# A change to a kernel

A Trainium2 kernel in raw Bass. Each change is traced through the code before it is run; then its result is given, and at the end why.

## The inputs

From the reference program:

~~~python
D_MODEL = 1024
BATCH = 1
SEQ = 512
DEPTH = 2
CHUNK = 64
ROPE_THETA = 10000.0
EPS = 1e-6
NEG = -1e30
N_BRANCH = 3
A_HEADS = 8
A_KV_HEADS = 2
A_HEAD_DIM = 64
A_WINDOW = 128
A_WIN_CHUNKS = A_WINDOW // CHUNK
A_WIDTH = A_HEADS * A_HEAD_DIM
A_KV_WIDTH = A_KV_HEADS * A_HEAD_DIM
B_HEADS = 4
B_KEY_DIM = 64
B_VAL_DIM = 128
B_GATE_RANK = 16
B_GATE_TAU = 16.0
B_KW = B_HEADS * B_KEY_DIM
B_WIDTH = B_HEADS * B_VAL_DIM
C_HEADS = 8
C_Q_RANK = 256
C_KV_RANK = 128
C_NOPE = 64
C_ROPE = 32
C_V = 64
C_WIDTH = C_HEADS * C_V
Q_BLOCK = 128
IN_SIZES = (
    A_WIDTH, A_KV_WIDTH, A_KV_WIDTH, A_WIDTH,
    B_KW, B_KW, B_WIDTH, B_GATE_RANK, B_WIDTH,
    C_Q_RANK, C_KV_RANK, C_ROPE, C_WIDTH,
    N_BRANCH * D_MODEL,
)
IN_WIDTH = sum(IN_SIZES)
kernel_name = "hybrid_swa_gla_mla_gated_merge"
_drawn_inputs = setup_inputs
def setup_inputs(seed: int = 0) -> dict:
    key = jax.random.key(seed)
    ks = jax.random.split(key, 18)
    f32 = jnp.float32
    def nrm(k, shape, scale):
        return jax.random.normal(k, shape, f32) * scale
    return {
        "x": nrm(ks[0], (BATCH, SEQ, D_MODEL), 1.0),
        "norm_g": 1.0 + nrm(ks[1], (DEPTH, D_MODEL), 0.02),
        "w_in": nrm(ks[2], (DEPTH, D_MODEL, IN_WIDTH), D_MODEL ** -0.5),
        "a_sinks": nrm(ks[3], (DEPTH, A_HEADS), 0.5),
        "w_oa": nrm(ks[4], (DEPTH, A_WIDTH, D_MODEL), A_WIDTH ** -0.5),
        "w_alpha": nrm(ks[5], (DEPTH, B_GATE_RANK, B_KW), B_GATE_RANK ** -0.5),
        "b_alpha": nrm(ks[6], (DEPTH, B_KW), 0.1),
        "b_head_g": 1.0 + nrm(ks[7], (DEPTH, B_VAL_DIM), 0.02),
        "w_ob": nrm(ks[8], (DEPTH, B_WIDTH, D_MODEL), B_WIDTH ** -0.5),
        "cq_g": 1.0 + nrm(ks[9], (DEPTH, C_Q_RANK), 0.02),
        "w_uq": nrm(ks[10], (DEPTH, C_Q_RANK, C_HEADS * (C_NOPE + C_ROPE)), C_Q_RANK ** -0.5),
        "ckv_g": 1.0 + nrm(ks[11], (DEPTH, C_KV_RANK), 0.02),
        "w_ukv": nrm(ks[12], (DEPTH, C_KV_RANK, C_HEADS * (C_NOPE + C_V)), C_KV_RANK ** -0.5),
        "w_oc": nrm(ks[13], (DEPTH, C_WIDTH, D_MODEL), C_WIDTH ** -0.5),
        "w_out": nrm(ks[14], (DEPTH, D_MODEL, D_MODEL), D_MODEL ** -0.5),
        "final_g": 1.0 + nrm(ks[15], (D_MODEL,), 0.02),
    }
def setup_inputs(seed=0):
    import zlib
    import numpy as np
    out = dict(_drawn_inputs(seed))
    spreads = {}
    factors = {'norm_g': 2.807,
     'a_sinks': 64.0,
     'b_alpha': 2.679,
     'b_head_g': 6.168,
     'cq_g': 8.0,
     'ckv_g': 8.0,
     'final_g': 8.214}
    for name, (base, spread) in spreads.items():
        noise = np.random.default_rng([zlib.crc32(name.encode()), seed]).standard_normal(out[name].shape)
        drawn = base * np.exp(spread * noise) if base else spread * noise
        out[name] = __import__('jax').numpy.asarray(drawn.astype(out[name].dtype))
    for name, factor in factors.items():
        out[name] = (out[name] * factor).astype(out[name].dtype)
    return out
~~~

## The kernel

This version passes the check below. Parts that the changes do not touch are left out, as marked.

~~~python
from contextlib import ExitStack
import numpy as np
import concourse.bass as bass
from concourse import mybir
F32 = mybir.dt.float32
F32R = mybir.dt.float32r
ALU = mybir.AluOpType
ACT = mybir.ActivationFunctionType
AX_X = mybir.AxisListType.X
DEPTH, D, S, CHUNK, P = 2, 1024, 512, 64, 128
EPS, NEG = 1e-6, -1e30
KT = D // P
TT = S // P
NC = S // CHUNK
A_HEADS, A_KV, A_DH = 8, 2, 64
GROUP = A_HEADS // A_KV
B_HEADS, B_DK, B_DV, B_RANK, B_TAU = 4, 64, 128, 16, 16.0
C_HEADS, C_QR, C_KVR, C_NOPE, C_ROPE, C_V = 8, 256, 128, 64, 32, 64
C_DH = C_NOPE + C_ROPE
A_SCALE, C_SCALE = A_DH ** -0.5, C_DH ** -0.5
BR = 512 // P
PX, PY = 0, 1
PQA = 2
PN1 = 6
PQB = 10
PCQ, PCKV = 12, 14
PN2 = 15
PG = [19, 35, 54]
PM = [23, 39, 58]
PO = [31, 50, 66]
PUKV, PUQ = 47, 48
PW = 70
PIECES = 78
RAW, HL = 3, 3
def outputs_of(p):
    if PN1 <= p < PN1 + 4 or PN2 <= p < PN2 + 4:
        return 0
    if any(o <= p < o + 4 for o in PO):
        return 2
    return {PUKV: 8, PUQ: 3, PUQ + 1: 3}.get(p, 1)
def first_output(p):
    return sum(outputs_of(q) for q in range(p))
def signals_before(p):
    return sum(max(outputs_of(q), 1) for q in range(p))
def make_schedule():
    todo = [("split_x", 0)]
    def piece(*ps):
        for p in ps:
            for q in range(4):
                todo.append(("quarter", 4 * p + q))
    def step(*names):
        for name, i in names:
            todo.append((name, i))
    piece(PX, PY)
    step(("rms", 0))
    piece(PQA)
    step(("rstd_nat", 0))
    piece(PQA + 1, PQA + 2)
    step(("gla_gate", 0))
# ... lines 60 to 87 left out
    def quarters(n):
        for _ in range(min(n, len(fill))):
            q = fill.pop(0)
            todo.append(("quarter", q))
            if q in silus:
                todo.append(("silu", silus[q]))
# ... lines 94 to 129 left out
SCHEDULE = make_schedule()
AUX = [s for s in SCHEDULE if s[0] in ("rms", "rstd_nat", "gla_gate", "gla_decay", "gla_end", "latent",
                                       "gla_norm", "turn_y")]
G_X, G_BH, G_CQ, G_CKV, SINKS = 0, 8, 9, 11, 12
PARAMS = 20
ONES, IDENT, LATER, MEMBER = 0, 128, 256, 384
CONSTS = 386
class Signal:
    def __init__(self, ctx, nc, name, per_layer, before=0):
        self.sem = ctx.enter_context(nc.semaphore(name))
        self.per_layer, self.before = per_layer, before
    def at(self, layer, n):
        assert n > 0 or self.before > 0, "a wait on a register's value needs it above zero"
        return layer * self.per_layer + (self.before + max(n, 0))
def build_hybrid_trunk(nc, x_t, pieces, params, alpha, tables, consts, final_g, out_t, k_rope_dram, q_rope_dram):
    with ExitStack() as ctx:
        def sb(name, shape, dt=F32):
            return ctx.enter_context(nc.sbuf_tensor(name, shape, dt))
        def sig(name, per_layer, before=0):
            return Signal(ctx, nc, name, per_layer, before)
        xt = sb("xt", [P, KT, S])
        act_hi = sb("act_hi", [P, KT, S], F32R)
        act_lo = sb("act_lo", [P, KT, S], F32R)
        raw = sb("raw", [P, RAW, 1024])
        w_hi = sb("w_hi", [P, HL, 1024], F32R)
        w_lo = sb("w_lo", [P, HL, 1024], F32R)
        gates = sb("gates", [P, 12, S])
# ... lines 157 to 164 left out
        rstd = sb("rstd", [P, S])
# ... lines 166 to 169 left out
        par_all = sb("par_all", [P, DEPTH, PARAMS])
        par = sb("par", [P, PARAMS])
        alpha_all = sb("alpha_all", [P, DEPTH, B_HEADS * B_DK])
        w_alpha = sb("w_alpha", [P, B_HEADS * B_DK])
        fin_g = sb("fin_g", [P, KT])
# ... lines 175 to 198 left out
        sq = [merged[:, 0, :], merged[:, 1, :]]
        sq_sum, ln_ms, ab1, second = merged[:, 2, :], merged[:, 3, :], merged[:, 4, :], merged[:, 5, :]
# ... lines 201 to 209 left out
        ring = [ctx.enter_context(nc.psum_tensor(f"ring{i}", [P, S], F32)) for i in range(3)]
        nat = [ctx.enter_context(nc.psum_tensor(f"nat{i}", [P, S], F32)) for i in range(4)]
        aux = ctx.enter_context(nc.psum_tensor("aux", [P, S], F32))
        turn_bank, o_bank = nat[2], nat[3]
        raw_loaded = [sig(f"raw_loaded{i}", 16 * PIECES // RAW) for i in range(RAW)]
        setup_loaded = sig("setup_loaded", 0)
        eps_set = sig("eps_set", 0)
        hi_split, lo_split = sig("hi_split", PIECES), sig("lo_split", PIECES)
        proj_done = sig("proj_done", signals_before(PIECES), 1)
        proj_free = sig("proj_free", first_output(PIECES), 1)
        par_set = sig("par_set", 2)
        x_hi, x_lo, x_sq, x_acc = sig("x_hi", KT), sig("x_lo", KT), sig("x_sq", KT), sig("x_acc", KT)
        aux_ready, aux_free = sig("aux_ready", len(AUX)), sig("aux_free", len(AUX), 1)
        n_norms = 3 + B_HEADS
        log_set, rough_set, newton = sig("log_set", n_norms), sig("rough_set", n_norms), sig("newton", 2 * n_norms)
        rstd_set = sig("rstd_set", 1)
# ... lines 226 to 249 left out
        sink_neg = sig("sink_neg", 1)
        merged_set = sig("merged_set", 2 * KT)
        merge_hi, merge_lo = sig("merge_hi", KT), sig("merge_lo", KT)
        out_scaled, out_sent = sig("out_scaled", 0), sig("out_sent", 0)
        def gate_index(p):
            for b in range(3):
                if PG[b] <= p < PG[b] + 4:
                    return b, p - PG[b]
                if PM[b] <= p < PM[b] + 8:
                    return b, 4 + p - PM[b]
            return None
        def attention_of(step):
            if step < TT * A_KV:
                return "a", step // A_KV, step % A_KV, step // A_KV
            c = step - TT * A_KV
            return "c", c // C_HEADS, c % C_HEADS, TT + c // C_HEADS
        block = ctx.enter_context(nc.Block())
        @block.sync
        def _(sp):
            for i in range(RAW):
                sp.dma_start(raw[:, i, :], pieces[i]).then_inc(raw_loaded[i].sem, 16)
            with sp.Fori(1, DEPTH * PIECES // RAW) as group:
                for i in range(RAW):
                    sp.wait_ge(lo_split.sem, group * RAW + (i - RAW + 1))
                    sp.dma_start(raw[:, i, :], pieces[group * RAW + i]).then_inc(raw_loaded[i].sem, 16)
            for j in range(KT):
                sp.wait_ge(out_scaled.sem, j + 1)
                sp.dma_start(out_t[:, j, :], gates[:, j, :]).then_inc(out_sent.sem, 16)
            sp.wait_ge(out_sent.sem, 16 * KT)
        @block.gpsimd
        def _(pool):
            with pool.Fori(0, DEPTH * PIECES // RAW) as group:
                for i in range(RAW):
                    pool.wait_ge(hi_split.sem, group * RAW + (i + 1))
                    nc.gpsimd.tensor_tensor(w_lo[:, i, :], raw[:, i, :], w_hi[:, i, :].bitcast(F32),
                                            ALU.subtract).then_inc(lo_split.sem, 1)
        @block.tensor
        def _(pe):
            def project(layer, quarter):
# ... lines 289 to 291 left out
                if part == 0:
                    pe.wait_ge(lo_split.sem, lo_split.at(layer, p + 1))
                natural = PN1 <= p < PN1 + 4 or PN2 <= p < PN2 + 4
                n_out = outputs_of(p)
# ... lines 296 to 307 left out
                for n in range(lo, hi):
# ... lines 309 to 347 left out
                    if p == PX:
                        pe.wait_ge(x_lo.sem, x_lo.at(layer, k + 1))
                    elif p == PW:
                        pe.wait_ge(merge_lo.sem, merge_lo.at(layer, k + 1))
# ... lines 352 to 356 left out
                        mm = pe.matmul(dst, stationary, moving, start=start and i == 0, stop=stop and i == 2)
                    if done:
                        mm.then_inc(proj_done.sem, 1)
            def aux_bank(layer, u):
                pe.wait_ge(aux_free.sem, aux_free.at(layer, u))
            pe.wait_ge(setup_loaded.sem, 16 * 7)
            pe.sem_inc(proj_done.sem, 1)
            with pe.Fori(0, DEPTH) as layer:
                u = 0
                for name, i in SCHEDULE:
                    if name == "quarter":
                        project(layer, i)
                        continue
                    if (name, i) == ("rms", 0):
                        aux_bank(layer, u)
                        pe.wait_ge(x_acc.sem, x_acc.at(layer, KT))
                        mm = pe.matmul(aux[:, :], ones, sq_sum, start=True, stop=True)
                    elif name == "rstd_nat":
                        aux_bank(layer, u)
                        pe.wait_ge(rstd_set.sem, rstd_set.at(layer, 1))
                        for t in range(TT):
                            mm = pe.transpose(aux[:, t * P:(t + 1) * P], rstd[:, t * P:(t + 1) * P], ident)
# ... lines 379 to 403 left out
                    elif name == "gla_state":
                        ready, n = (nat_free, 8) if i < 2 else (state_set, 4 * (i - 1))
                        value = pe.snap(ready.at(layer, n))
                        pe.lower_val(value)
                        pe.wait_ge(setup_loaded.sem, 16 * 7)
                        pe.wait_ge(ready.sem, value)
                        bank = nat[i % 2]
                        for c in range(2):
                            rows = slice(CHUNK * c, CHUNK * (c + 1))
                            bank = nat[2 * (i % 2) + c]
                            for h in range(B_HEADS):
                                half = slice(64 * (h % 2), 64 * (h % 2) + 64)
                                col = (h // 2) * P
                                mm = pe.matmul(bank[half, col:col + P], k_dec[rows, i, h * B_DK:(h + 1) * B_DK],
                                               v_b[rows, i, h * B_DV:(h + 1) * B_DV], start=True, stop=True)
                        mm.then_inc(state_in.sem, 1)
                    elif name == "gla_read":
                        if i == 0:
                            pe.wait_ge(state_set.sem, state_set.at(layer, 2 * NC))
                        half = slice(64 * (i % 2), 64 * (i % 2) + 64)
                        for c in range(NC):
                            cs = slice(CHUNK * c, CHUNK * (c + 1))
                            mm = pe.matmul(nat[i][:, cs], state[half, c, i // 2, :], q_b[half, i // 2, cs],
                                           start=True, stop=True)
                        mm.then_inc(read_done.sem, 1)
                    elif name == "gla_norm":
                        aux_bank(layer, u)
                        pe.wait_ge(read_sq.sem, read_sq.at(layer, i + 1))
                        mm = pe.matmul(aux[:, :], ones, o_sq[i % 2], start=True, stop=True)
                    elif name == "score_a":
                        qt, g = divmod(i, A_KV)
                        ready, n = (read_norm, B_HEADS) if i < 2 else (exp_done, i - 1)
                        value = pe.snap(ready.at(layer, n))
                        pe.lower_val(value)
                        pe.wait_ge(setup_loaded.sem, 16 * 7)
                        pe.wait_ge(ready.sem, value)
                        bank = nat[i % 2]
                        for hh in range(GROUP):
                            h = g * GROUP + hh
                            for c in range(2):
                                q0 = qt * P + c * CHUNK
                                k0, skip = (q0 - CHUNK, 0) if q0 else (0, CHUNK)
                                mm = pe.matmul(bank[c * 64:c * 64 + 64, hh * P + skip:(hh + 1) * P],
                                               q_a[:, h, q0:q0 + CHUNK],
                                               k_a[:, g, k0:q0 + CHUNK], start=True, stop=True)
                        mm.then_inc(scores_done.sem, 1)
                    elif name == "score_c":
                        qt, h = divmod(i, C_HEADS)
# ... lines 452 to 468 left out
                    elif name in ("value_a", "value_c"):
# ... lines 470 to 485 left out
                        else:
                            for b in range(qt + 1):
                                mm = pe.matmul(o_bank[:, h * C_V:(h + 1) * C_V], pt[:, b * P:(b + 1) * P],
                                               v_c[:, b, h * C_V:(h + 1) * C_V], start=b == 0, stop=b == qt)
                        mm.then_inc(value_done.sem, 1)
                    elif name == "turn_y":
                        aux_bank(layer, u)
# ... lines 493 to 495 left out
                    if (name, i) in AUX:
                        mm.then_inc(aux_ready.sem, 1)
                        u += 1
            pe.wait_ge(x_acc.sem, x_acc.at(DEPTH, KT))
            pe.wait_ge(aux_free.sem, aux_free.at(DEPTH, 0))
            pe.matmul(aux[:, :], ones, sq_sum, start=True, stop=True).then_inc(aux_ready.sem, 1)
        @block.scalar
        def _(act):
            def split_hi(layer, p):
                i = p % RAW
                act.wait_ge(raw_loaded[i].sem, raw_loaded[i].at(layer, 16 * (p // RAW + 1)))
                act.wait_ge(proj_done.sem, proj_done.at(layer, signals_before(p - HL + 1) if p >= HL else 0))
                nc.scalar.activation(w_hi[:, p % HL, :], raw[:, i, :], ACT.Copy).then_inc(hi_split.sem, 1)
            def rms_of(layer, u, place, dst, n, tmp):
                act.wait_ge(aux_ready.sem, aux_ready.at(layer, u + 1))
                nc.scalar.activation(tmp, aux[:, :], ACT.Ln, scale=1.0 / n, bias=eps[:, 0:1]).then_inc(log_set.sem, 1)
                act.wait_ge(log_set.sem, log_set.at(layer, place + 1))
                nc.scalar.activation(dst, tmp, ACT.Exp, scale=-0.5).then_inc(rough_set.sem, 1)
            def squares(layer):
                for j in range(KT):
                    if j >= 2:
                        act.wait_ge(x_acc.sem, x_acc.at(layer, j - 1))
                    nc.scalar.activation(sq[j % 2], xt[:, j, :], ACT.Square).then_inc(x_sq.sem, 1)
            act.dma_start(par_all[:, :, :], params).then_inc(setup_loaded.sem, 16)
            for j in range(2):
                half = slice(j * KT // 2, (j + 1) * KT // 2)
                act.dma_start(xt[:, half, :], x_t[:, half, :]).then_inc(setup_loaded.sem, 16)
            act.dma_start(con[:, :], consts).then_inc(setup_loaded.sem, 16)
            act.dma_start(alpha_all[96:96 + B_RANK + 1, :, :], alpha).then_inc(setup_loaded.sem, 16)
            act.dma_start(rope[:, :, :], tables).then_inc(setup_loaded.sem, 16)
            act.dma_start(fin_g[:, :], final_g).then_inc(setup_loaded.sem, 16)
            act.wait_ge(eps_set.sem, 1)
            act.wait_ge(setup_loaded.sem, 16 * 7)
            with act.Fori(0, DEPTH) as layer:
                u = 0
                for name, i in SCHEDULE:
                    if name == "split_x":
                        act.wait_ge(proj_free.sem, proj_free.at(layer, 0))
                        nc.scalar.activation(par[:, :], par_all[:, bass.ds(layer, 1), :].rearrange("p a n -> p (a n)"),
                                             ACT.Copy).then_inc(par_set.sem, 1)
                        nc.scalar.activation(w_alpha[96:96 + B_RANK + 1, :],
                                             alpha_all[96:96 + B_RANK + 1, bass.ds(layer, 1), :].rearrange(
                                                 "p a n -> p (a n)"), ACT.Copy).then_inc(par_set.sem, 1)
                        split_hi(layer, 0)
                        act.wait_ge(par_set.sem, par_set.at(layer, 1))
                        for j in range(KT):
                            nc.scalar.activation(act_hi[:, j, :], xt[:, j, :], ACT.Copy,
                                                 scale=par[:, G_X + j:G_X + j + 1]).then_inc(x_hi.sem, 1)
                            if j < HL - 1:
                                split_hi(layer, j + 1)
                        squares(layer)
                    elif name == "quarter" and i % 4 == 3:
                        p = i // 4
                        if p + HL < PIECES:
                            split_hi(layer, p + HL)
                        g = gate_index(p)
                        if g is not None:
                            b, j = g
                            act.wait_ge(proj_free.sem, proj_free.at(layer, first_output(p) + 1))
                            nc.scalar.activation(gates[:, j if j >= 4 else 8 + j, :], gates[:, j, :],
                                                 ACT.Tanh).then_inc(gate_tanh.sem, 1)
                        if p in (PCQ, PCQ + 1, PCKV):
                            n = p - PCQ
                            act.wait_ge(proj_free.sem, proj_free.at(layer, first_output(p) + 1))
                            if n == 2:
                                act.wait_ge(lat_acc.sem, lat_acc.at(layer, 1))
                            elif n == 0:
                                act.wait_ge(x_acc.sem, x_acc.at(layer, KT))
                            nc.scalar.activation(sq[n % 2], latent[:, n, :], ACT.Square).then_inc(lat_sq.sem, 1)
                        if p >= PO[2] and p < PO[2] + 4:
                            for o in range(2):
                                j = 2 * (p - PO[2]) + o
                                act.wait_ge(merged_set.sem, merged_set.at(layer, KT + j + 1))
                                nc.scalar.activation(act_hi[:, j, :], merged[:, j, :], ACT.Copy,
                                                     scale=0.5).then_inc(merge_hi.sem, 1)
                        if p == PUKV:
                            act.wait_ge(k_rope_saved.sem, k_rope_saved.at(layer, 32))
                            act.wait_ge(read_done.sem, read_done.at(layer, B_HEADS))
                            act.dma_start(k_c[C_NOPE:C_DH, :, :],
                                          k_rope_dram.unsqueeze(1).broadcast_to([C_ROPE, C_HEADS, S])
                                          ).then_inc(k_rope_placed.sem, 16)
                        if p == PUQ:
                            act.wait_ge(rope_out.sem, rope_out.at(layer, 24))
                            for half in range(2):
                                act.dma_start(q_rope_dram[half], work[:, 2 * half, :]).then_inc(q_rope_saved.sem, 16)
                            act.wait_ge(q_rope_saved.sem, q_rope_saved.at(layer, 32))
                            for half in range(2):
# ... lines 583 to 650 left out
                    elif name == "turn":
# ... lines 652 to 656 left out
                        nc.scalar.activation(prob_t[i % 2][:, 0:n], turn_bank[:, 0:n],
                                             ACT.Copy).then_inc(turn_out.sem, 1)
                    elif name == "turn_y":
                        act.wait_ge(y_pre_set.sem, y_pre_set.at(layer, BR + i + 1))
                        if i % TT == 0:
                            act.wait_ge(proj_done.sem, proj_done.at(layer, signals_before(PO[i // TT] + 4)))
                        ts = slice((i % TT) * P, (i % TT + 1) * P)
                        nc.scalar.activation(y_hi[:, :, ts], y_pre[:, :].rearrange("p (f n) -> p f n", f=BR),
                                             ACT.Copy).then_inc(y_hi_set.sem, 1)
                    if (name, i) in AUX:
                        u += 1
            act.wait_ge(proj_free.sem, proj_free.at(DEPTH, 0))
            squares(DEPTH)
            rms_of(DEPTH, 0, 0, rstd[:, :], D, ln_ms)
        @block.vector
        def _(dve):
            def add_squares(layer):
                for j in range(KT):
                    dve.wait_ge(x_sq.sem, x_sq.at(layer, j + 1))
                    if j == 0:
                        nc.vector.tensor_copy(sq_sum, sq[0]).then_inc(x_acc.sem, 1)
                    else:
                        dve.wait_ge(x_acc.sem, x_acc.at(layer, j))
                        nc.vector.tensor_tensor(sq_sum, sq_sum, sq[j % 2], ALU.add).then_inc(x_acc.sem, 1)
            def refine(layer, u, place, y, n):
                dve.wait_ge(rough_set.sem, rough_set.at(layer, place + 1))
                nc.vector.tensor_tensor(y_nat[:, :], y, y, ALU.mult).then_inc(newton.sem, 1)
                dve.wait_ge(newton.sem, newton.at(layer, 2 * place + 1))
                nc.vector.scalar_tensor_tensor(y_nat[:, :], aux[:, :], n * EPS, y_nat[:, :], ALU.add,
                                               ALU.mult).then_inc(aux_free.sem, 1)
                dve.wait_ge(aux_free.sem, aux_free.at(layer, u + 1))
                nc.vector.tensor_scalar(y_nat[:, :], y_nat[:, :], -0.5 / n, 1.5, ALU.mult,
                                        ALU.add).then_inc(newton.sem, 1)
                dve.wait_ge(newton.sem, newton.at(layer, 2 * place + 2))
                return nc.vector.tensor_tensor(y, y_nat[:, :], y, ALU.mult)
            def rotary_products(layer, before, first, second_half, cos, sin, rows, last_reader=None):
                if before:
                    dve.wait_ge(rope_out.sem, rope_out.at(layer, before))
                ops = [(0, first, cos), (1, second_half, sin), (2, second_half, cos), (3, first, sin)]
                for n, (slot, half, table) in enumerate(ops):
                    last = nc.vector.tensor_tensor(work[rows, slot, :], half, table, ALU.mult)
                    last.then_inc(rope_prod.sem, 1)
            def evacuated(layer, p, n=1):
                dve.wait_ge(proj_done.sem, proj_done.at(layer, signals_before(p) + n))
            nc.vector.memset(eps[:, :], EPS).then_inc(eps_set.sem, 1)
            dve.wait_ge(setup_loaded.sem, 16 * 7)
            for free in (proj_free, aux_free, y_nat_set):
                dve.sem_inc(free.sem, 1)
            with dve.Fori(0, DEPTH) as layer:
                u = 0
                for name, i in SCHEDULE:
                    if name == "split_x":
                        for j in range(KT):
                            dve.wait_ge(x_hi.sem, x_hi.at(layer, j + 1))
                            nc.vector.scalar_tensor_tensor(act_lo[:, j, :], xt[:, j, :], par[:, G_X + j:G_X + j + 1],
                                                           act_hi[:, j, :].bitcast(F32), ALU.mult,
                                                           ALU.subtract).then_inc(x_lo.sem, 1)
                        add_squares(layer)
                        nc.vector.tensor_scalar(neg_sink[:, :], par[:, SINKS:SINKS + A_HEADS], -1.0, None,
                                                ALU.mult).then_inc(sink_neg.sem, 1)
                        nc.vector.memset(ab1[96:128, :], 1.0).then_inc(ones_row.sem, 1)
                        nc.vector.memset(v_as[0:64, 0, :], 0.0).then_inc(v_cleared.sem, 1)
                    elif name == "rms":
                        refine(layer, u, 0, rstd[:, :], D).then_inc(rstd_set.sem, 1)
                        dve.wait_ge(rstd_set.sem, rstd_set.at(layer, 1))
                        nc.vector.tensor_tensor(cos_r, rope[:, 0, :], rstd[:, :], ALU.mult).then_inc(rope_scaled.sem, 1)
                        nc.vector.tensor_tensor(sin_r, rope[:, 1, :], rstd[:, :], ALU.mult).then_inc(rope_scaled.sem, 1)
                        dve.wait_ge(rope_scaled.sem, rope_scaled.at(layer, 2))
                        evacuated(layer, PY)
                        rx, ry = ring[first_output(PX) % 3], ring[first_output(PY) % 3]
                        rotary_products(layer, 0, rx[0:64, :], ry[0:64, :], cos_r[0:64, :], sin_r[0:64, :], slice(0, 64))
                        dve.wait_ge(ones_row.sem, ones_row.at(layer, 1))
                        nc.vector.tensor_tensor(ab1[64:112, :], rx[64:112, :], rstd[64:112, :],
                                                ALU.mult).then_inc(proj_free.sem, 1)
                        nc.vector.tensor_tensor(second[64:80, :], ry[64:80, :], rstd[64:80, :],
                                                ALU.mult).then_inc(proj_free.sem, 1)
                        dve.wait_ge(proj_free.sem, proj_free.at(layer, 2))
                        for g in range(A_KV):
                            rows = slice(32 * g, 32 * g + 32)
# ... lines 736 to 869 left out
                    elif name == "quarter" and i % 4 == 3:
# ... lines 871 to 955 left out
                        elif p in (PUQ, PUQ + 1):
# ... lines 957 to 970 left out
                            for o in ((2,) if p == PUQ else (0, 1, 2)):
# ... lines 972 to 974 left out
                                nc.vector.tensor_copy(q_c[0:64, h, :], r[0:64, :])
                                nc.vector.tensor_copy(q_c[0:64, h + 1, :], r[64:128, :]).then_inc(proj_free.sem, 1)
                        elif p >= PW:
                            evacuated(layer, p)
                            nc.vector.tensor_tensor(xt[:, p - PW, :], xt[:, p - PW, :], res,
                                                    ALU.add).then_inc(proj_free.sem, 1)
                    if (name, i) in AUX:
                        u += 1
            add_squares(DEPTH)
            refine(DEPTH, 0, 0, rstd[:, :], D).then_inc(rstd_set.sem, 1)
            dve.wait_ge(rstd_set.sem, rstd_set.at(DEPTH, 1))
            for j in range(KT):
                nc.vector.scalar_tensor_tensor(gates[:, j, :], xt[:, j, :], fin_g[:, j:j + 1], rstd[:, :], ALU.mult,
                                               ALU.mult).then_inc(out_scaled.sem, 1)
def pack_pieces(w_in, w_oa, w_ob, w_oc, w_uq, w_ukv, w_out):
    off = dict(zip(("qa", "ka", "va", "ga", "qb", "kb", "vb", "ab", "gb", "cq", "ckv", "kr", "gc", "mg"),
                   np.cumsum([0, 512, 128, 128, 512, 256, 256, 512, 16, 512, 256, 128, 32, 512])))
    out = np.zeros((DEPTH, PIECES, P, 1024), w_in.dtype)
    def put(layer, p, w, cols, tiles=None):
        w = w[:, cols].reshape(-1, P, len(cols))
        w = w if tiles is None else w[tiles]
        out[layer, p, :, :w.shape[0] * w.shape[2]] = w.transpose(1, 0, 2).reshape(P, -1)
    for l in range(DEPTH):
        w = w_in[l]
        for p, half in ((PX, 0), (PY, 1)):
            ka = [off["ka"] + 64 * g + 32 * half + r for g in range(A_KV) for r in range(32)]
            kr = [off["kr"] + 16 * half + r for r in range(16)]
            tile = out[l, p].reshape(P, KT, P)
            src = w.reshape(KT, P, -1).transpose(1, 0, 2)
            tile[:, :, 0:64] = src[:, :, ka]
            tile[:, :, 64:80] = src[:, :, kr]
            if half == 0:
                tile[:, :, 96:112] = src[:, :, off["ab"]:off["ab"] + B_RANK]
        for n in range(2):
            for half in range(2):
                put(l, PQA + 2 * n + half, w, [off["qa"] + 64 * (4 * n + h) + 32 * half + r
                                               for h in range(4) for r in range(32)])
        for n in range(4):
            put(l, PN1 + n, w, [*range(off["kb"], off["kb"] + 256), *range(off["va"], off["va"] + 128)],
                slice(2 * n, 2 * n + 2))
            put(l, PN2 + n, w, list(range(off["vb"], off["vb"] + 512)), slice(2 * n, 2 * n + 2))
        for n in range(2):
            put(l, PQB + n, w, list(range(off["qb"] + P * n, off["qb"] + P * n + P)))
            put(l, PCQ + n, w, list(range(off["cq"] + P * n, off["cq"] + P * n + P)))
        put(l, PCKV, w, list(range(off["ckv"], off["ckv"] + P)))
        for b, (gate, branch, wo) in enumerate((("gb", 1, w_ob), ("ga", 0, w_oa), ("gc", 2, w_oc))):
            for n in range(4):
                put(l, PG[b] + n, w, list(range(off[gate] + P * n, off[gate] + P * n + P)))
                put(l, PO[b] + n, wo[l], list(range(256 * n, 256 * n + 256)))
            for n in range(8):
                c = off["mg"] + D * branch + P * n
                put(l, PM[b] + n, w, list(range(c, c + P)))
        kv = C_NOPE + C_V
        put(l, PUKV, w_ukv[l], [kv * h + C_NOPE + r for h in range(C_HEADS) for r in range(C_V)]
            and [kv * h + r for h in range(C_HEADS) for r in range(C_NOPE)]
            + [kv * h + C_NOPE + r for h in range(C_HEADS) for r in range(C_V)])
        first = [C_DH * h + C_NOPE + r for h in range(C_HEADS) for r in range(16)]
        nope = [C_DH * h + r for h in range(C_HEADS) for r in range(C_NOPE)]
        put(l, PUQ, w_uq[l], first + [c + 16 for c in first] + nope[0:P])
        put(l, PUQ + 1, w_uq[l], nope[P:])
        for n in range(KT):
            put(l, PW + n, w_out[l], list(range(P * n, P * n + P)))
    return out.reshape(DEPTH * PIECES, P, 1024)
def rotary_tables():
    out = np.zeros((P, 4, S), np.float32)
    pos = np.arange(S, dtype=np.float32)
    for n, dim in enumerate((A_DH, C_ROPE)):
        inv = (10000.0 ** (-np.arange(0, dim, 2) / dim)).astype(np.float32)
        ang = (inv[:, None] * pos[None, :]).astype(np.float32)
        reps = P // len(inv)
        out[:, 2 * n] = np.tile(np.cos(ang), (reps, 1))
        out[:, 2 * n + 1] = np.tile(np.sin(ang), (reps, 1))
    return out
def constant_table():
    t = np.arange(P)
    same = t[:, None] // CHUNK == t[None, :] // CHUNK
    out = np.zeros((P, CONSTS), np.float32)
    out[:, ONES:ONES + P] = 1.0
    out[:, IDENT:IDENT + P] = np.eye(P)
    out[:, LATER:LATER + P] = (same & (t[:, None] > t[None, :])) / B_TAU
    out[:, MEMBER:MEMBER + 2] = (t[:, None] // CHUNK == np.arange(2)[None, :]) / B_TAU
    return out
def kernel(x, norm_g, w_in, a_sinks, w_oa, w_alpha, b_alpha, b_head_g, w_ob, cq_g, w_uq, ckv_g, w_ukv, w_oc, w_out,
# ... lines 1058 to 1063 left out
    params = np.zeros((P, DEPTH, PARAMS), x.dtype)
# ... lines 1065 to 1080 left out
    aps = [nc.dram_tensor(name, a.shape, mybir.dt.from_np(a.dtype), kind="ExternalInput").ap()
           for name, a in arrays.items()]
    out_t = nc.dram_tensor("out_t", (P, KT, S), F32, kind="ExternalOutput").ap()
    k_rope_dram = nc.dram_tensor("k_rope_dram", (C_ROPE, S), F32, kind="Internal").ap()
    q_rope_dram = nc.dram_tensor("q_rope_dram", (2, P, S), F32, kind="Internal").ap()
# ... lines 1086 to 1090 left out
~~~

## The check

Each version is built for the chip and then run in the instruction-level simulator with its race detector on. The run must end, and the outputs must be finite and agree with the reference within bounds. A version can fail by a data race, a semaphore race, a deadlock, NaN or inf, wrong values, a read of memory that it has not written, or a refusal by the build. The simulator fills memory that was never written with NaN and refuses most reads of bytes that still belong to an earlier tile.

## Change 1, to the kernel above

~~~diff
--- before.py
+++ after.py
@@ -51,8 +51,10 @@
     def step(*names):
         for name, i in names:
             todo.append((name, i))
-    piece(PX, PY)
+    piece(PX)
     step(("rms", 0))
+    piece(PY)
+    step(("rope_k", 0))
     piece(PQA)
     step(("rstd_nat", 0))
     piece(PQA + 1, PQA + 2)
@@ -140,7 +142,7 @@
         self.per_layer, self.before = per_layer, before
     def at(self, layer, n):
         assert n > 0 or self.before > 0, "a wait on a register's value needs it above zero"
-        return layer * self.per_layer + (self.before + max(n, 0))
+        return layer * self.per_layer + (self.before + max(n, 1 - self.before))
 def build_hybrid_trunk(nc, x_t, pieces, params, alpha, tables, consts, final_g, out_t, k_rope_dram, q_rope_dram):
     with ExitStack() as ctx:
         def sb(name, shape, dt=F32):
@@ -212,13 +214,16 @@
         aux = ctx.enter_context(nc.psum_tensor("aux", [P, S], F32))
         turn_bank, o_bank = nat[2], nat[3]
         raw_loaded = [sig(f"raw_loaded{i}", 16 * PIECES // RAW) for i in range(RAW)]
-        setup_loaded = sig("setup_loaded", 0)
+        par_loaded, setup_loaded = sig("par_loaded", 0), sig("setup_loaded", 0)
+        x_loaded = [sig(f"x_loaded{i}", 0) for i in range(KT // 2)]
         eps_set = sig("eps_set", 0)
         hi_split, lo_split = sig("hi_split", PIECES), sig("lo_split", PIECES)
-        proj_done = sig("proj_done", signals_before(PIECES), 1)
-        proj_free = sig("proj_free", first_output(PIECES), 1)
+        proj_done = sig("proj_done", signals_before(PIECES), HL + 1)
+        proj_free = sig("proj_free", first_output(PIECES), KT)
         par_set = sig("par_set", 2)
-        x_hi, x_lo, x_sq, x_acc = sig("x_hi", KT), sig("x_lo", KT), sig("x_sq", KT), sig("x_acc", KT)
+        x_hi, x_lo = sig("x_hi", KT), sig("x_lo", KT)
+        x_sq, x_acc, pool_sq = sig("x_sq", KT), sig("x_acc", KT, KT - 1), sig("pool_sq", 0)
+        act_used = sig("act_used", 3, 3)
         aux_ready, aux_free = sig("aux_ready", len(AUX)), sig("aux_free", len(AUX), 1)
         n_norms = 3 + B_HEADS
         log_set, rough_set, newton = sig("log_set", n_norms), sig("rough_set", n_norms), sig("newton", 2 * n_norms)
@@ -250,7 +255,9 @@
         sink_neg = sig("sink_neg", 1)
         merged_set = sig("merged_set", 2 * KT)
         merge_hi, merge_lo = sig("merge_hi", KT), sig("merge_lo", KT)
-        out_scaled, out_sent = sig("out_scaled", 0), sig("out_sent", 0)
+        gained, scaled_dve, scaled_pool = sig("gained", 0), sig("scaled_dve", 0), sig("scaled_pool", 0)
+        out_sent = [sig("out_sent_sp", 0), sig("out_sent_act", 0)]
+        DVE_TILES = 3
         def gate_index(p):
             for b in range(3):
                 if PG[b] <= p < PG[b] + 4:
@@ -263,6 +270,7 @@
                 return "a", step // A_KV, step % A_KV, step // A_KV
             c = step - TT * A_KV
             return "c", c // C_HEADS, c % C_HEADS, TT + c // C_HEADS
+        SETUP = 16 * 4
         block = ctx.enter_context(nc.Block())
         @block.sync
         def _(sp):
@@ -272,17 +280,36 @@
                 for i in range(RAW):
                     sp.wait_ge(lo_split.sem, group * RAW + (i - RAW + 1))
                     sp.dma_start(raw[:, i, :], pieces[group * RAW + i]).then_inc(raw_loaded[i].sem, 16)
-            for j in range(KT):
-                sp.wait_ge(out_scaled.sem, j + 1)
-                sp.dma_start(out_t[:, j, :], gates[:, j, :]).then_inc(out_sent.sem, 16)
-            sp.wait_ge(out_sent.sem, 16 * KT)
+            for j in range(DVE_TILES):
+                sp.wait_ge(scaled_dve.sem, j + 1)
+                sp.dma_start(out_t[:, j, :], gates[:, j, :]).then_inc(out_sent[0].sem, 16)
+            sp.wait_ge(out_sent[0].sem, 16 * DVE_TILES)
+            sp.wait_ge(out_sent[1].sem, 16 * (KT - DVE_TILES))
         @block.gpsimd
         def _(pool):
-            with pool.Fori(0, DEPTH * PIECES // RAW) as group:
+            def low_part(i, count):
+                pool.wait_ge(hi_split.sem, count)
+                nc.gpsimd.tensor_tensor(w_lo[:, i, :], raw[:, i, :], w_hi[:, i, :].bitcast(F32),
+                                        ALU.subtract).then_inc(lo_split.sem, 1)
+            for j in range(KT - 1):
+                pool.wait_ge(x_loaded[j // 2].sem, 16)
+                if j == 0:
+                    nc.gpsimd.tensor_tensor(sq_sum, xt[:, 0, :], xt[:, 0, :], ALU.mult).then_inc(x_acc.sem, 1)
+                else:
+                    if j > 1:
+                        pool.wait_ge(x_acc.sem, j)
+                    nc.gpsimd.tensor_tensor(ab1, xt[:, j, :], xt[:, j, :], ALU.mult).then_inc(pool_sq.sem, 1)
+                    pool.wait_ge(pool_sq.sem, j)
+                    nc.gpsimd.tensor_tensor(sq_sum, sq_sum, ab1, ALU.add).then_inc(x_acc.sem, 1)
+                if j in (0, 3, 6):
+                    low_part(j // 3, j // 3 + 1)
+            with pool.Fori(1, DEPTH * PIECES // RAW) as group:
                 for i in range(RAW):
-                    pool.wait_ge(hi_split.sem, group * RAW + (i + 1))
-                    nc.gpsimd.tensor_tensor(w_lo[:, i, :], raw[:, i, :], w_hi[:, i, :].bitcast(F32),
-                                            ALU.subtract).then_inc(lo_split.sem, 1)
+                    low_part(i, group * RAW + (i + 1))
+            pool.wait_ge(rstd_set.sem, rstd_set.at(DEPTH, 1))
+            for j in range(DVE_TILES, KT):
+                pool.wait_ge(gained.sem, j + 1)
+                nc.gpsimd.tensor_tensor(gates[:, j, :], gates[:, j, :], rstd[:, :], ALU.mult).then_inc(scaled_pool.sem, 1)
         @block.tensor
         def _(pe):
             def project(layer, quarter):
@@ -357,10 +384,12 @@
                         mm = pe.matmul(dst, stationary, moving, start=start and i == 0, stop=stop and i == 2)
                     if done:
                         mm.then_inc(proj_done.sem, 1)
+                if p == PIECES - 1 and part < 3:
+                    mm.then_inc(act_used.sem, 1)
             def aux_bank(layer, u):
                 pe.wait_ge(aux_free.sem, aux_free.at(layer, u))
-            pe.wait_ge(setup_loaded.sem, 16 * 7)
-            pe.sem_inc(proj_done.sem, 1)
+            pe.sem_inc(proj_done.sem, proj_done.before)
+            pe.sem_inc(act_used.sem, act_used.before)
             with pe.Fori(0, DEPTH) as layer:
                 u = 0
                 for name, i in SCHEDULE:
@@ -369,7 +398,8 @@
                         continue
                     if (name, i) == ("rms", 0):
                         aux_bank(layer, u)
-                        pe.wait_ge(x_acc.sem, x_acc.at(layer, KT))
+                        pe.wait_ge(setup_loaded.sem, SETUP)
+                        pe.wait_ge(x_acc.sem, x_acc.at(layer, 1))
                         mm = pe.matmul(aux[:, :], ones, sq_sum, start=True, stop=True)
                     elif name == "rstd_nat":
                         aux_bank(layer, u)
@@ -405,7 +435,7 @@
                         ready, n = (nat_free, 8) if i < 2 else (state_set, 4 * (i - 1))
                         value = pe.snap(ready.at(layer, n))
                         pe.lower_val(value)
-                        pe.wait_ge(setup_loaded.sem, 16 * 7)
+                        pe.wait_ge(setup_loaded.sem, SETUP)
                         pe.wait_ge(ready.sem, value)
                         bank = nat[i % 2]
                         for c in range(2):
@@ -435,7 +465,7 @@
                         ready, n = (read_norm, B_HEADS) if i < 2 else (exp_done, i - 1)
                         value = pe.snap(ready.at(layer, n))
                         pe.lower_val(value)
-                        pe.wait_ge(setup_loaded.sem, 16 * 7)
+                        pe.wait_ge(setup_loaded.sem, SETUP)
                         pe.wait_ge(ready.sem, value)
                         bank = nat[i % 2]
                         for hh in range(GROUP):
@@ -496,7 +526,7 @@
                     if (name, i) in AUX:
                         mm.then_inc(aux_ready.sem, 1)
                         u += 1
-            pe.wait_ge(x_acc.sem, x_acc.at(DEPTH, KT))
+            pe.wait_ge(x_acc.sem, x_acc.at(DEPTH, 1))
             pe.wait_ge(aux_free.sem, aux_free.at(DEPTH, 0))
             pe.matmul(aux[:, :], ones, sq_sum, start=True, stop=True).then_inc(aux_ready.sem, 1)
         @block.scalar
@@ -511,39 +541,40 @@
                 nc.scalar.activation(tmp, aux[:, :], ACT.Ln, scale=1.0 / n, bias=eps[:, 0:1]).then_inc(log_set.sem, 1)
                 act.wait_ge(log_set.sem, log_set.at(layer, place + 1))
                 nc.scalar.activation(dst, tmp, ACT.Exp, scale=-0.5).then_inc(rough_set.sem, 1)
-            def squares(layer):
-                for j in range(KT):
-                    if j >= 2:
-                        act.wait_ge(x_acc.sem, x_acc.at(layer, j - 1))
-                    nc.scalar.activation(sq[j % 2], xt[:, j, :], ACT.Square).then_inc(x_sq.sem, 1)
-            act.dma_start(par_all[:, :, :], params).then_inc(setup_loaded.sem, 16)
-            for j in range(2):
-                half = slice(j * KT // 2, (j + 1) * KT // 2)
-                act.dma_start(xt[:, half, :], x_t[:, half, :]).then_inc(setup_loaded.sem, 16)
+            def square(layer, n):
+                act.wait_ge(x_acc.sem, x_acc.at(layer, n - 2))
+                nc.scalar.activation(sq[n % 2], xt[:, (n - 2) % KT, :], ACT.Square).then_inc(x_sq.sem, 1)
+            act.dma_start(par_all[:, :, :], params).then_inc(par_loaded.sem, 16)
+            for j in range(KT // 2):
+                act.dma_start(xt[:, 2 * j:2 * j + 2, :], x_t[:, 2 * j:2 * j + 2, :]).then_inc(x_loaded[j].sem, 16)
             act.dma_start(con[:, :], consts).then_inc(setup_loaded.sem, 16)
             act.dma_start(alpha_all[96:96 + B_RANK + 1, :, :], alpha).then_inc(setup_loaded.sem, 16)
             act.dma_start(rope[:, :, :], tables).then_inc(setup_loaded.sem, 16)
             act.dma_start(fin_g[:, :], final_g).then_inc(setup_loaded.sem, 16)
-            act.wait_ge(eps_set.sem, 1)
-            act.wait_ge(setup_loaded.sem, 16 * 7)
+            act.wait_ge(par_loaded.sem, 16)
             with act.Fori(0, DEPTH) as layer:
                 u = 0
                 for name, i in SCHEDULE:
                     if name == "split_x":
-                        act.wait_ge(proj_free.sem, proj_free.at(layer, 0))
+                        split_hi(layer, 0)
                         nc.scalar.activation(par[:, :], par_all[:, bass.ds(layer, 1), :].rearrange("p a n -> p (a n)"),
                                              ACT.Copy).then_inc(par_set.sem, 1)
+                        act.wait_ge(par_set.sem, par_set.at(layer, 1))
+                        for j in range(KT):
+                            act.wait_ge(x_loaded[j // 2].sem, 16)
+                            act.wait_ge(proj_free.sem, proj_free.at(layer, j + 1 - KT))
+                            if j < 6:
+                                act.wait_ge(act_used.sem, act_used.at(layer, j // 2 - 2))
+                            nc.scalar.activation(act_hi[:, j, :], xt[:, j, :], ACT.Copy,
+                                                 scale=par[:, G_X + j:G_X + j + 1]).then_inc(x_hi.sem, 1)
+                            if j == 2:
+                                split_hi(layer, 1)
+                        square(layer, 1)
+                        split_hi(layer, 2)
+                        act.wait_ge(setup_loaded.sem, SETUP)
                         nc.scalar.activation(w_alpha[96:96 + B_RANK + 1, :],
                                              alpha_all[96:96 + B_RANK + 1, bass.ds(layer, 1), :].rearrange(
                                                  "p a n -> p (a n)"), ACT.Copy).then_inc(par_set.sem, 1)
-                        split_hi(layer, 0)
-                        act.wait_ge(par_set.sem, par_set.at(layer, 1))
-                        for j in range(KT):
-                            nc.scalar.activation(act_hi[:, j, :], xt[:, j, :], ACT.Copy,
-                                                 scale=par[:, G_X + j:G_X + j + 1]).then_inc(x_hi.sem, 1)
-                            if j < HL - 1:
-                                split_hi(layer, j + 1)
-                        squares(layer)
                     elif name == "quarter" and i % 4 == 3:
                         p = i // 4
                         if p + HL < PIECES:
@@ -560,7 +591,7 @@
                             if n == 2:
                                 act.wait_ge(lat_acc.sem, lat_acc.at(layer, 1))
                             elif n == 0:
-                                act.wait_ge(x_acc.sem, x_acc.at(layer, KT))
+                                act.wait_ge(x_acc.sem, x_acc.at(layer, 1))
                             nc.scalar.activation(sq[n % 2], latent[:, n, :], ACT.Square).then_inc(lat_sq.sem, 1)
                         if p >= PO[2] and p < PO[2] + 4:
                             for o in range(2):
@@ -568,6 +599,9 @@
                                 act.wait_ge(merged_set.sem, merged_set.at(layer, KT + j + 1))
                                 nc.scalar.activation(act_hi[:, j, :], merged[:, j, :], ACT.Copy,
                                                      scale=0.5).then_inc(merge_hi.sem, 1)
+                        if p > PW:
+                            act.wait_ge(proj_free.sem, proj_free.at(layer, first_output(p)))
+                            square(layer, p - PW + 1)
                         if p == PUKV:
                             act.wait_ge(k_rope_saved.sem, k_rope_saved.at(layer, 32))
                             act.wait_ge(read_done.sem, read_done.at(layer, B_HEADS))
@@ -665,19 +699,25 @@
                                              ACT.Copy).then_inc(y_hi_set.sem, 1)
                     if (name, i) in AUX:
                         u += 1
-            act.wait_ge(proj_free.sem, proj_free.at(DEPTH, 0))
-            squares(DEPTH)
+            for j in range(KT):
+                act.wait_ge(proj_free.sem, proj_free.at(DEPTH, j + 1 - KT))
+                if j == KT - 1:
+                    square(DEPTH, 1)
+                nc.scalar.activation(gates[:, j, :], xt[:, j, :], ACT.Copy,
+                                     scale=fin_g[:, j:j + 1]).then_inc(gained.sem, 1)
             rms_of(DEPTH, 0, 0, rstd[:, :], D, ln_ms)
+            for j in range(DVE_TILES, KT):
+                act.wait_ge(scaled_pool.sem, j - DVE_TILES + 1)
+                act.dma_start(out_t[:, j, :], gates[:, j, :]).then_inc(out_sent[1].sem, 16)
         @block.vector
         def _(dve):
-            def add_squares(layer):
-                for j in range(KT):
-                    dve.wait_ge(x_sq.sem, x_sq.at(layer, j + 1))
-                    if j == 0:
-                        nc.vector.tensor_copy(sq_sum, sq[0]).then_inc(x_acc.sem, 1)
-                    else:
-                        dve.wait_ge(x_acc.sem, x_acc.at(layer, j))
-                        nc.vector.tensor_tensor(sq_sum, sq_sum, sq[j % 2], ALU.add).then_inc(x_acc.sem, 1)
+            def add_square(layer, n):
+                dve.wait_ge(x_sq.sem, x_sq.at(layer, n))
+                if n == 2:
+                    nc.vector.tensor_copy(sq_sum, sq[0]).then_inc(x_acc.sem, 1)
+                else:
+                    dve.wait_ge(x_acc.sem, x_acc.at(layer, n - 1))
+                    nc.vector.tensor_tensor(sq_sum, sq_sum, sq[n % 2], ALU.add).then_inc(x_acc.sem, 1)
             def refine(layer, u, place, y, n):
                 dve.wait_ge(rough_set.sem, rough_set.at(layer, place + 1))
                 nc.vector.tensor_tensor(y_nat[:, :], y, y, ALU.mult).then_inc(newton.sem, 1)
@@ -699,9 +739,8 @@
             def evacuated(layer, p, n=1):
                 dve.wait_ge(proj_done.sem, proj_done.at(layer, signals_before(p) + n))
             nc.vector.memset(eps[:, :], EPS).then_inc(eps_set.sem, 1)
-            dve.wait_ge(setup_loaded.sem, 16 * 7)
             for free in (proj_free, aux_free, y_nat_set):
-                dve.sem_inc(free.sem, 1)
+                dve.sem_inc(free.sem, free.before)
             with dve.Fori(0, DEPTH) as layer:
                 u = 0
                 for name, i in SCHEDULE:
@@ -711,7 +750,7 @@
                             nc.vector.scalar_tensor_tensor(act_lo[:, j, :], xt[:, j, :], par[:, G_X + j:G_X + j + 1],
                                                            act_hi[:, j, :].bitcast(F32), ALU.mult,
                                                            ALU.subtract).then_inc(x_lo.sem, 1)
-                        add_squares(layer)
+                        add_square(layer, 1)
                         nc.vector.tensor_scalar(neg_sink[:, :], par[:, SINKS:SINKS + A_HEADS], -1.0, None,
                                                 ALU.mult).then_inc(sink_neg.sem, 1)
                         nc.vector.memset(ab1[96:128, :], 1.0).then_inc(ones_row.sem, 1)
@@ -719,8 +758,10 @@
                     elif name == "rms":
                         refine(layer, u, 0, rstd[:, :], D).then_inc(rstd_set.sem, 1)
                         dve.wait_ge(rstd_set.sem, rstd_set.at(layer, 1))
+                        dve.wait_ge(setup_loaded.sem, SETUP)
                         nc.vector.tensor_tensor(cos_r, rope[:, 0, :], rstd[:, :], ALU.mult).then_inc(rope_scaled.sem, 1)
                         nc.vector.tensor_tensor(sin_r, rope[:, 1, :], rstd[:, :], ALU.mult).then_inc(rope_scaled.sem, 1)
+                    elif name == "rope_k":
                         dve.wait_ge(rope_scaled.sem, rope_scaled.at(layer, 2))
                         evacuated(layer, PY)
                         rx, ry = ring[first_output(PX) % 3], ring[first_output(PY) % 3]
@@ -978,14 +1019,16 @@
                             evacuated(layer, p)
                             nc.vector.tensor_tensor(xt[:, p - PW, :], xt[:, p - PW, :], res,
                                                     ALU.add).then_inc(proj_free.sem, 1)
+                            if p > PW:
+                                add_square(layer, p - PW + 1)
                     if (name, i) in AUX:
                         u += 1
-            add_squares(DEPTH)
+            add_square(DEPTH, 1)
             refine(DEPTH, 0, 0, rstd[:, :], D).then_inc(rstd_set.sem, 1)
             dve.wait_ge(rstd_set.sem, rstd_set.at(DEPTH, 1))
-            for j in range(KT):
-                nc.vector.scalar_tensor_tensor(gates[:, j, :], xt[:, j, :], fin_g[:, j:j + 1], rstd[:, :], ALU.mult,
-                                               ALU.mult).then_inc(out_scaled.sem, 1)
+            for j in range(DVE_TILES):
+                dve.wait_ge(gained.sem, j + 1)
+                nc.vector.tensor_tensor(gates[:, j, :], gates[:, j, :], rstd[:, :], ALU.mult).then_inc(scaled_dve.sem, 1)
 def pack_pieces(w_in, w_oa, w_ob, w_oc, w_uq, w_ukv, w_out):
     off = dict(zip(("qa", "ka", "va", "ga", "qb", "kb", "vb", "ab", "gb", "cq", "ckv", "kr", "gc", "mg"),
                    np.cumsum([0, 512, 128, 128, 512, 256, 256, 512, 16, 512, 256, 128, 32, 512])))
~~~

### Trace

1. The hunks, in order.
- `make_schedule`: `rms` follows PX alone; new step `rope_k` follows PY.
- `Signal.at`: the clamp becomes `max(n, 1 - self.before)`.
- Semaphores: `par_loaded`, four `x_loaded`, `pool_sq`, `act_used` are new; `before` is 4 for `proj_done`, 8 for `proj_free`, 7 for `x_acc`. `gained`, `scaled_dve`, `scaled_pool` and two `out_sent` replace the old output pair. `SETUP` is 64.
- Sync: stores tiles 0 to 2, waits on both `out_sent`.
- Pool: seven start-up squares into `sq_sum` via `ab1`, first three `low_part` calls interleaved, scaling of `gates` 3 to 7.
- PE: `act_used` increments, initial `sem_inc` values, later setup waits, `x_acc.at(layer, 1)`.
- ACT: `square`, split loads, reordered `split_x`, squares at `p > PW`, gain tail, five stores.
- DVE: `add_square`, setup wait moved to `rms`, `rope_k` branch, shorter tail.

2. `at`. With `before` 1 the bound is 0, as before. With `before` 0 the assertion already forces n of at least 1. Only signals with a larger `before` change. `proj_free` now permits n down to -7. Could a ring wait with negative n free the wrong bank? Outputs per layer: 55 pieces of 1, 12 of 2, and 8+3+3, so 93 = 31 * 3. Banks `n % 3` continue across the layer edge, so counting back into the previous layer is consistent. The guard inside `project` is left out; a wait for output n-3 stays right.

3. Pool start-up. j=0 writes `sq_sum` (`x_acc` 1), then `low_part(0, 1)`. At j=1 the product to `ab1` raises `pool_sq` to 1, and the add reads `sq_sum` after `pool_sq` only. Is the j=0 write finished? The Trainium skill's GPSIMD page says each core takes the next instruction when its own share is done, and completion needs all eight cores; so completion of the later product covers the earlier one. At j=2, `x_acc >= 2` covers both the `ab1` reuse and `sq_sum`. At j=6 `x_acc` ends at 7, `pool_sq` at 6. All operands are in SBUF, which Pool may touch. The writer of `xt` is the DMA, waited by `x_loaded[j // 2]`.

4. Start-up cycle. `low_part(1, 2)` after j=3 needs the ACT's `split_hi(layer, 1)`, issued after `act_hi` tile 2: this needs `x_loaded`, `proj_free` (DVE adds 8), `act_used` (PE adds 3, wait 1 or 2). `low_part(2, 3)` after j=6 needs `split_hi(layer, 2)`, behind `square(0, 1)`, which waits `x_acc.at(0, -1)` = 6. Pool reaches 6 at j=5, before that `low_part`. PE's PX wants `lo_split` 1, PY wants 2, PQA wants 3; none feeds back. The loop then starts at group 1 with `hi_split` 4 and ends at group 51, so all 156 pieces are covered.

5. Counters of the squares. Layer 0: `add_square(0, 1)` waits `x_sq` 1 and `x_acc` 7, then makes 8. PE's `rms` waits exactly 8. At p=71 the call is n=2, at p=77 n=8: seven more, giving 15. Layer 1 gives 16 at its start and 23 at its end. The tail: `square(DEPTH, 1)` waits 22, `add_square(DEPTH, 1)` waits 23 and `x_sq` 17, makes 24; PE waits 16+7+1 = 24. Pool and DVE both increment `x_acc`, but DVE's first follows its wait for 7, so no wait can be met by a mix.

6. Which tiles are summed? n=1 squares `(1-2) % 8` = 7, n=2 tile 0, n=8 tile 6. Pool covers 0 to 6 at start. n=2 copies rather than adds, resetting `sq_sum`. Every tile enters once per norm.

7. Squares during PW write `merged` 0 and 1, and DVE writes `merged` 2. Could merged values still be needed? ACT at p=71 waits `proj_free.at(layer, first_output(71))`, so PW tile 0 is evacuated. PE's PW products waited `merge_lo` for every k, so the final conversion of all merged tiles is over. The same wait places `xt` tile 0's update before its square. `square` n=3 waits `x_acc.at(L, 1)`, already met since the start of the layer; slot 1's latent use is covered by the `proj_free` wait at p=71. At the layer edge n=1 waits for add 7, last reader of slot 1. DVE increments `proj_free` before waiting for `x_sq`, so the ACT and DVE do not block each other.

8. Layer edge, `act_hi`. Tile 6 waits only `proj_free.at(layer, -1)` and no `act_used`; piece 77's last quarter may still read it. Is that a race? `split_hi(layer, 0)` comes first, and for p=0 waits `proj_done.at(1, 0)`, which is every signal of layer 0 plus 4. All PE reads are done, so tile 6, `par`, `w_alpha` and `w_hi` are free. For `xt` tile j, `proj_free.at(1, j - 7)` means 86 + j outputs freed; piece PW + j is output 85 + j, hence updated. DVE's `act_lo` follows `x_hi` and inherits this.

9. The removed waits. `par_all` is covered by `par_loaded`. `alpha_all` and `fin_g` follow ACT's wait for 64 in `split_x`, `con` follows PE's in `rms`, `rope` follows DVE's in `rms`. Four loads remain on `setup_loaded`, 4 * 16 = 64, and every wait is for the full total. `w_alpha` moves later; its PE wait is left out, yet ACT writes it before `rms_of`, whose `rough_set` leads to `rstd_set`, waited by PE in `rstd_nat` before `gla_gate`.

10. `eps_set` loses its only waiter. Does the `Ln` bias read `eps` early? `rms_of` waits `aux_ready`, PE's matmul waited `x_acc` 8, and that increment sits on a DVE datapath operation later than the memset. The Trainium skill's PSUM page calls the VectorE queue strict FIFO and says engine-attached updates fire on completion. The bare `sem_inc` alone would prove nothing, but this chain does not rest on it.

11. `ab1`: Pool's last read is its add at `x_acc` 7; DVE's memset of rows 96 to 127 comes after `add_square(0, 1)` waited for 7. `rope_k` keeps `evacuated(layer, PY)` and both `rope_scaled` increments precede it. Neither new name enters AUX, so `u` agrees on all engines. PE at `rms` no longer waits for PY; DVE reads the PX and PY outputs in `ring` only in `rope_k`.

12. Tail. ACT writes `gates` j after PW j is freed, long past the merge's reads. `rstd_set.at(2, 1)` = 3 matches two layers plus the final one. Pool needs `gained` 4 to 8, then `scaled_pool` 1 to 5 opens five ACT stores; DVE handles 0 to 2 after `gained`. Sync waits 48 and 80, matching 3 and 5 stores. ACT's `gained` writes precede `rms_of`, so nobody waits on a later instruction of its own chain.

13. Remaining risk: a left-out line that still waits `x_acc.at(layer, KT)` mid-layer would hang, but no printed line does. The riskiest new access is ACT overwriting `act_hi` 6 in layer 1, closed by the `proj_done` wait inside `split_hi(layer, 0)`. No fault follows from the printed code, so the forecast is that the version passes.

Verdict before the run: it passes the check (chance of passing: 85 in 100).

### Result

The version passed the check.

## Why change 1 passed

A near version failed with a data race:

~~~text
RaceCondition: Single-core race (core 0)
READ(xt) without proper synchronization with prior op WRITE(xt) which is DVE instruction #428, but this READ is only synchronized with DVE instructions through #427.
Prior Instruction I-6460 : DVE TensorTensor wait:S[proj_done]>=R[DVE_tmp_6457] out=[dt.float32@xt_set:[[4096, 128], [1, 512]]] in=[dt.float32@xt_set:[[4096, 128], [1, 512]], dt.float32@ring1_set:[[512, 128], [1, 512]]] op=AluOpType.add  update:S[proj_free]++1
[cut]
~~~

From that version to this one:

~~~diff
--- before.py
+++ after.py
@@ -601,4 +601,5 @@
                                                      scale=0.5).then_inc(merge_hi.sem, 1)
                         if p > PW:
+                            act.wait_ge(proj_free.sem, proj_free.at(layer, first_output(p)))
                             square(layer, p - PW + 1)
                         if p == PUKV:
~~~

The easiest place to break is the square that ACT now takes inside the output projection. At p = 71 `square(layer, 2)` reads `xt` tile 0, which DVE has just updated at p = 70. Its own wait, `x_acc.at(layer, n - 2)`, is 8·layer + 7, already passed when `add_square(layer, 1)` made 8·layer + 8. Later squares are no better covered: n = 4 waits for add 2, which DVE issues before it updates tile 2. `split_hi(layer, p + HL)` waits on `raw_loaded` and on PE's `proj_done`, not on DVE's `proj_free`.

The line that holds is `act.wait_ge(proj_free.sem, proj_free.at(layer, first_output(p)))`. At p = 71 it asks for outputs 0 to 85, and the tile 0 addition frees output 85.

The near version lacks exactly this line. Its message names a READ of `xt` against a DVE add that reads `ring1` and increments `proj_free`, with the read ordered only through DVE #427 while the write is #428. Since 85 % 3 = 1, the pair is likely tile 0's add and the square at p = 71. Outputs 88 and 91 also use `ring1`, and the message prints no tile offset. The rule, a semaphore wait between one engine's write and another's read, comes from the message and from the skill's overview: engines synchronise only through semaphores.

On a chip. No chip run of this version is shown, and a pass in the simulator leaves that open.

The trace in hindsight. The forecast was right. Step 7 decided it: the `proj_free` wait at p = 71 "places `xt` tile 0's update before its square", which is what the near version lacks. Step 13 named the `act_hi` tile 6 overwrite as riskiest; its closing wait in `split_hi(layer, 0)` is real, but the near run points to step 7's access. Recounted: 93 outputs, `x_acc` 8, 15, 16, 23, 24, and 86 + j outputs freed at the layer edge. Step 11's "Neither new name enters AUX" is wrong in its wording: `rope_k` is the only new name, and `rms` was and stays in `AUX`; `u` still agrees. Step 8 frees `par` because "All PE reads are done", but the printed reads of `par` are on ACT and DVE, so that reason does not cover it by itself. Step 2's ring guard and step 9's place of `rms_of` and the `w_alpha` wait rest on left-out lines; the pass settles for the simulator step 13's doubt about an unseen `x_acc.at(layer, KT)` wait.

To carry over. When a read is moved in among another engine's in-place updates, compute which update each wait proves finished: a wait that guards the scratch buffer or the running sum need not cover the tile being read.
